# A change to a kernel

A Trainium2 kernel in Tile for eight cores. Each change is traced through the code before it is run; then its result is given, and at the end why.

## The inputs

From the reference program:

~~~python
D_MODEL = 2048
BATCH = 1
SEQ = 256
DEPTH = 2
HEAD_DIM = 128
HA = 8
GA = 2
RA = HA // GA
HB = 8
WIN = 128
BLK = 128
GRID_W = 64
NA_KH = 8
NA_KW = 16
ROT_DIM = HEAD_DIM // 4
ROPE_THETA = 500000.0
D_FF = 5632
CONV_W = 3
EPS = 1e-6
NEG_INF = -1e30
QA_W = HA * HEAD_DIM
KA_W = GA * HEAD_DIM
QB_W = HB * HEAD_DIM
IN_SIZES = (QA_W, KA_W, KA_W, QB_W, QB_W, QB_W, D_MODEL, D_MODEL)
IN_COLS = QA_W + 2 * KA_W + 3 * QB_W + 2 * D_MODEL
kernel_name = "hybrid_window_gqa_neighbourhood_convffn_adaln"
_drawn_inputs = setup_float32
def setup_float32(seed: int = 0) -> dict:
    key = jax.random.key(0)
    ks = jax.random.split(key, 22)
    def nrm(k, shape, scale):
        return jax.random.normal(k, shape, jnp.float32) * scale
    L, D = DEPTH, D_MODEL
    return {
        "x": nrm(ks[0], (BATCH, SEQ, D), 1.0),
        "c": nrm(ks[1], (BATCH, D), 1.0),
        "ada_w": nrm(ks[2], (L, D, 6 * D), 0.5 * D ** -0.5),
        "ada_b": nrm(ks[3], (L, 6 * D), 0.02),
        "norm_mix": 1.0 + nrm(ks[4], (L, D), 0.05),
        "norm_ffn": 1.0 + nrm(ks[5], (L, D), 0.05),
        "w_in": nrm(ks[6], (L, D, IN_COLS), D ** -0.5),
        "qn_a": 1.0 + nrm(ks[7], (L, HEAD_DIM), 0.05),
        "kn_a": 1.0 + nrm(ks[8], (L, HEAD_DIM), 0.05),
        "qn_b": 1.0 + nrm(ks[9], (L, HEAD_DIM), 0.05),
        "kn_b": 1.0 + nrm(ks[10], (L, HEAD_DIM), 0.05),
        "sink_a": nrm(ks[11], (L, HA), 1.0),
        "rel_bias_b": nrm(ks[12], (L, HB, 2 * NA_KH - 1, 2 * NA_KW - 1), 0.5),
        "w_proj_a": nrm(ks[13], (L, QA_W, D), QA_W ** -0.5),
        "w_proj_b": nrm(ks[14], (L, QB_W, D), QB_W ** -0.5),
        "w_out": nrm(ks[15], (L, D, D), D ** -0.5),
        "w_up": nrm(ks[16], (L, D, 2 * D_FF), D ** -0.5),
        "conv_w": nrm(ks[17], (L, CONV_W, 2 * D_FF), CONV_W ** -0.5),
        "conv_b": nrm(ks[18], (L, 2 * D_FF), 0.02),
        "w_down": nrm(ks[19], (L, D_FF, D), D_FF ** -0.5),
    }
def setup_float32(seed=0):
    import zlib
    import numpy as np
    out = dict(_drawn_inputs(seed))
    spreads = {}
    factors = {'norm_mix': 8.0,
     'qn_a': 8.0,
     'kn_a': 8.0,
     'qn_b': 8.0,
     'kn_b': 8.0,
     'sink_a': 8.0,
     'conv_b': 7.016}
    for name, (base, spread) in spreads.items():
        noise = np.random.default_rng([zlib.crc32(name.encode()), seed]).standard_normal(out[name].shape)
        drawn = base * np.exp(spread * noise) if base else spread * noise
        out[name] = __import__('jax').numpy.asarray(drawn.astype(out[name].dtype))
    for name, factor in factors.items():
        out[name] = (out[name] * factor).astype(out[name].dtype)
    return out
def setup_inputs():
    return {k: jnp.asarray(v).astype(jnp.bfloat16) for k, v in setup_float32(0).items()}
~~~

## The kernel

This version passes the check below.

~~~python
from collections import deque
import ml_dtypes
import numpy as np
import concourse.bass as bass
import concourse.tile as tile
from concourse import mybir
A = mybir.AluOpType
AF = mybir.ActivationFunctionType
F32 = mybir.dt.float32
F32R = mybir.dt.float32r
F16 = mybir.dt.float16
U16 = mybir.dt.uint16
BF = mybir.dt.bfloat16
X = mybir.AxisListType.X
ENG = mybir.EngineType
ALL = [list(range(8))]
EPS = 1e-6
NEG = -1e30
FF = 5632
FC = 704
HALF = ((0, 128), (128, 128))
CONV = ((0, 127), (127, 129))
def input_shard_spec():
    c8 = ("core_a", "core_b", "hbm")
    return {
        "norm_mix": (None, c8),
        "norm_ffn": (None, c8),
        "w_proj_a": (None, None, c8),
        "w_proj_b": (None, None, c8),
        "w_out": (None, None, c8),
        "w_down": (None, c8, None),
    }
def _tables():
    p = np.arange(128)
    ident = np.eye(128)
    rot = np.zeros((128, 32))
    for i in range(16):
        rot[i + 16, i] = -1.0
        rot[i, i + 16] = 1.0
    pos = np.arange(256)
    inv = np.float32(500000.0) ** (-np.arange(0, 32, 2, dtype=np.float32) / np.float32(32))
    ang = (pos[None, :].astype(np.float32) * inv[:, None].astype(np.float32)).astype(np.float64)
    trig = np.zeros((2, 32, 2, 256))
    trig[:, :, 0] = 1.0
    for h in range(2):
        trig[0, 16 * h:16 * h + 16, 0] = np.cos(ang)
        trig[0, 16 * h:16 * h + 16, 1] = np.sin(ang)
    k = np.arange(256)
    mask = np.zeros((2, 128, 2, 256))
    for t in range(2):
        q = 255 - (p + 128 * t)
        mask[0, :, t] = np.where(np.abs(q[:, None] - k[None, :]) <= 128, 0.0, NEG)
        start = np.clip(q % 64 - 8, 0, 48)[:, None]
        kc = (k % 64)[None, :]
        mask[1, :, t] = np.where((kc >= start) & (kc < start + 16), 0.0, NEG)
    flag = np.zeros((2, 128, 2))
    flag[0, :, 0] = 1.0
    flag[1, :, 1] = 1.0
    f32 = np.concatenate([ident, rot], axis=1).astype(np.float32)
    b16 = np.concatenate([ident, ident[::-1]], axis=1).astype(ml_dtypes.bfloat16)
    return f32, b16, trig.reshape(2, 32, 512).astype(np.float32), mask.reshape(2, 128, 512).astype(ml_dtypes.bfloat16), \
        flag.astype(np.float32)
def kernel(tc, ins, outs):
    nc = tc.nc
    out = outs[0]
    nc.scalar.preload_act_table_set("natural_log_exp_and_others")
    pid = nc.sync.partition_id()
    apid = nc.scalar.partition_id()
    ppid = nc.tensor.partition_id()
    f_np, b_np, trig_np, mask_np, flag_np = _tables()
    mm = nc.tensor.matmul
    act = nc.scalar.activation
    V = nc.vector
    with tc.sbuf_pool(name="const", bufs=1) as cp, tc.sbuf_pool(name="wts", bufs=1) as wp, \
            tc.sbuf_pool(name="work", bufs=1) as sp, tc.psum_pool(name="ps", bufs=1) as pp, \
            tc.tile_pool(name="dr", bufs=1, space=bass.MemoryType.DRAM) as dp, \
            tc.manual_schedule():
        def bank(tag="a", bufs=5):
            return pp.tile([128, 512], F32, name="pt_" + tag, tag=tag, bufs=bufs)
        def small():
            return bank("s", 2)
        def work(shape, dt, tag, bufs=2):
            return sp.tile(list(shape), dt, name=tag, tag=tag, bufs=bufs)
        def const(shape, dt, name):
            return cp.tile(list(shape), dt, name=name)
        dmas = []
        def load(dst, src, depth=3):
            d = nc.sync.dma_start(out=dst, in_=src)
            if len(dmas) >= depth:
                tc.add_manual_dep(d.ins, dmas[-depth].ins.name,
                                  mybir.DependencyInfo(mybir.DependencyClass.Sync, mybir.DependencyReason.DATA),
                                  reason="queue depth")
            dmas.append(d)
        fillers = deque()
        def fill(n):
            while n > 0 and fillers:
                try:
                    next(fillers[0])
                    n -= 1
                except StopIteration:
                    fillers.popleft()
        def drain(g):
            while g in fillers:
                fill(1)
        def filler(g):
            fillers.append(g)
            return g
        r128 = const([8, 128], BF, "r128")
        rc16 = const([16, 128], BF, "rc16")
        cb = const([128, 256], BF, "cb")
        cf = const([128, 160], F32, "cf")
        r256 = const([16, 256], BF, "r256")
        r704 = work([8, 2, FC], BF, "aT", 1)
        trig = const([32, 2, 256], F32, "trig")
        flag = const([128, 2], F32, "flag")
        maskt = work([128, 512], BF, "PT", 2)
        snk = const([1, 4], BF, "snk")
        tabpad = work([15, 4, 128], BF, "P", 2)
        tabd = dp.tile([15, 4, 128], BF, name="tabd")
        xb = work([128, 2, 256], BF, "P", 2)
        def ada_tile():
            return wp.tile([128, 8, 256], BF, name="ada", tag="ada", bufs=4)
        D = nc.scalar.dma_start
        D(out=rc16[:], in_=ins["c"][0].rearrange("(k p) -> k p", p=128))
        D(out=cb[:], in_=nc.inline_tensor(b_np, name="tab_b")[:, :])
        xs_in = []
        for t in range(2):
            xw = ada_tile()
            xv = xw[:].rearrange("p k c -> p (k c)")
            for h in range(2):
                load(xv[:, 1024 * h:1024 * h + 1024], ins["x"][0, 128 * t:128 * t + 128, 1024 * h:1024 * h + 1024])
            xs_in.append(xv)
        mods = {}
        adaw = {}
        def ada_load(l, parts):
            for part in parts:
                for h in range(2):
                    w = ada_tile()
                    for q in range(2):
                        k0 = 8 * h + 4 * q
                        load(w[:, 4 * q:4 * q + 4, :],
                             ins["ada_w"][l][128 * k0:128 * k0 + 512, bass.ds(pid * 256 + part * 2048, 256)].rearrange(
                                 "(k p) c -> p k c", p=128))
                    adaw[l, part, h] = w
        ada_load(0, (1, 0))
        for l in range(2):
            D(out=r256[6 * l:6 * l + 6, :],
              in_=ins["ada_b"][l].rearrange("(s c) -> s c", s=6)[:, bass.ds(apid * 256, 256)])
        D(out=r256[12:14, :], in_=ins["norm_mix"][:, :])
        D(out=r256[14:16, :], in_=ins["norm_ffn"][:, :])
        D(out=cf[:], in_=nc.inline_tensor(f_np, name="tab_f")[:, :])
        V.memset(tabpad[:], 0.0)
        ones = const([128, 128], F32, "ones")
        onesr = const([128, 128], F32R, "onesr")
        onesb = const([1, 128], BF, "onesb")
        epsc = const([128, 1], F32, "epsc")
        ident16 = const([128, 128], F16, "ident16")
        V.memset(ones[:], 1.0)
        V.tensor_copy(onesr[:], ones[:])
        V.memset(onesb[:], 1.0)
        V.memset(epsc[:], EPS)
        ident, rot = cf[:, 0:128], cf[0:32, 128:160]
        identb, revb = cb[:, 0:128], cb[:, 128:256]
        V.tensor_copy(ident16[:], identb)
        cs = const([128, 16], F32, "cs")
        cr = const([128, 16], F32, "cr")
        csb = const([128, 16, 2], BF, "csb")
        ps = small()
        mm(ps[:, 0:16], rc16[:], identb[0:16, 0:16], start=True, stop=True)
        V.tensor_copy(cr[:], ps[:, 0:16])
        act(cs[:], cr[:], AF.Exp, scale=-1.0)
        act(cs[:], cs[:], AF.Ln, bias=1.0)
        act(cs[:], cs[:], AF.Exp, scale=-1.0)
        V.tensor_tensor(cs[:], cs[:], cr[:], A.mult)
        V.tensor_copy(csb[:, :, 0], cs[:])
        V.tensor_tensor(csb[:, :, 1], cs[:], csb[:, :, 0], A.subtract)
        sq0 = const([128, 2], F32, "sq0")
        junk = work([128, 2, 2048], BF, "H", 2)
        act(junk[:, 0, :], xs_in[0], AF.Square, accum_out=sq0[:, 0:1])
        V.scalar_tensor_tensor(junk[:, 1, :], xs_in[1], 1.0, xs_in[1], A.mult, A.mult, accum_out=sq0[:, 1:2])
        def rows_of(tot, blocks, want_inv=True):
            nb = len(blocks)
            L = work([128, 2], F32, "nl")
            act(L[:, 0:nb], tot, AF.Ln, bias=epsc[:], scale=1.0 / 2048)
            res = []
            for s in (-0.5, 0.5):
                c = work([128, 2], F32, "nc_%d" % (s > 0))
                act(c[:, 0:nb], L[:, 0:nb], AF.Exp, scale=s)
                res.append(c)
            return res
        def bcast(ps, off, col, blocks):
            o = off
            for b, m in enumerate(blocks):
                if m == 1:
                    mm(ps[:, o:o + 1], ones[0:1, :], col[0:1, b:b + 1], start=True, stop=True)
                else:
                    dg = work([128, 128], F32, "diag")
                    V.tensor_scalar(dg[0:m, 0:m], ident[0:m, 0:m], col[0:m, b:b + 1], None, A.mult)
                    mm(ps[:, o:o + m], ones[0:m, :], dg[0:m, 0:m], start=True, stop=True)
                o += m
        pre = work([128, 256], F32, "pre")
        ipre = work([128, 256], F32, "ipre")
        rc, ic = rows_of(sq0[:], (128, 128))
        xT = work([128, 2, 256], F32, "xT")
        g1all = const([128, 8, 4], F32, "g1all")
        def modcol(l):
            if l not in mods:
                mods[l] = work([128, 6, 2], F32, "mod")
            return mods[l]
        def ada_gen(l, part, extra=None):
            mod = modcol(l)
            s = bank("ada", 1)
            n = 0
            for k in range(16):
                w = adaw[l, part, k // 8]
                for j in range(2):
                    mm(s[:, 2 * j:2 * j + 2], w[:, k % 8, 128 * j:128 * j + 128], csb[:, k, :],
                       start=k == 0 and j == 0, stop=k == 15 and j == 1)
                    n += 1
                    if n % 5 == 0:
                        yield
            sv = s[:, 0:4].rearrange("p (j h) -> p j h", h=2)
            V.tensor_tensor(mod[:, part, :], sv[:, :, 0], p256[:, :, 6 * l + part], A.add)
            V.tensor_tensor(mod[:, part, :], sv[:, :, 1], mod[:, part, :], A.add)
            yield
        def gfac(l, part, base):
            g = work([128, 2], F32, "gfac")
            V.tensor_scalar(g[:], modcol(l)[:, part, :], 1.0, None, A.add)
            V.tensor_tensor(g[:], g[:], p256[:, :, base + l], A.mult)
            return g
        def gather(dst, src, sem_pattern="R p f -> S p R f", how="repeat"):
            with tc.collective(replica_groups=ALL, shared_outs=[dst[:]], sems=1) as cc:
                inc = cc.remote_dma_broadcast_einops(dst[:], src[:], remote_sem=cc.sems[0], **{how: sem_pattern})
                cc.wait_inc(cc.sems[0], inc, acquire=[dst[:]])
        psr = small()
        bcast(psr, 0, rc, (128, 128))
        rs0 = work([128, 256], F32, "post", 2)
        V.tensor_copy(rs0[:], psr[:, 0:256])
        V.tensor_scalar(pre[:], rs0[:], 1.0, None, A.min)
        bcast(psr, 256, ic, (128, 128))
        V.tensor_scalar(ipre[:], psr[:, 256:512], 1.0, None, A.max)
        p256 = const([128, 2, 16], F32, "p256")
        ps = small()
        for j in range(2):
            mm(ps[:, 16 * j:16 * j + 16], r256[:, 128 * j:128 * j + 128], identb[0:16, 0:16], start=True, stop=True)
        V.tensor_copy(p256[:].rearrange("p a b -> p (a b)"), ps[:, 0:32])
        for _ in ada_gen(0, 1):
            pass
        xn = []
        for g in range(8):
            if g == 4:
                for _ in ada_gen(0, 0):
                    pass
                g0 = gfac(0, 1, 12)
                gsh = const([128, 4], F32, "gsh")
                V.tensor_copy(gsh[:, 0:2], g0[:])
                V.tensor_copy(gsh[:, 2:4], modcol(0)[:, 0, :])
                gather(g1all, gsh)
            ps = bank()
            for j in range(2):
                for t in range(2):
                    k = 2 * g + j
                    mm(ps[:, 256 * j + 128 * t:256 * j + 128 * t + 128], xs_in[t][:, 128 * k:128 * k + 128], identb,
                       start=True, stop=True)
            if g % 2 == 0:
                xn.append(work([128, 4, 256], F32, "ag", 5))
            V.tensor_tensor(xn[-1][:, 2 * (g % 2):2 * (g % 2) + 2, :], ps[:].rearrange("p (j t) -> p j t", j=2),
                            rs0[:].unsqueeze(1).broadcast_to([128, 2, 256]), A.mult)
        brev = work([128, 4, 2, 256], BF, "ag", 5)
        S = nc.sync.dma_start
        def small_loads():
            for i, n in enumerate(("qn_a", "kn_a", "qn_b", "kn_b")):
                S(out=r128[2 * i:2 * i + 2, :], in_=ins[n][:, :])
            S(out=flag[:], in_=nc.inline_tensor(flag_np, name="tab_flag")[bass.ds(pid // 4, 1)].rearrange("o p f -> (o p) f"))
            S(out=xb[:], in_=ins["x"][0, :, bass.ds(pid * 256, 256)].rearrange("(t p) c -> p t c", p=128))
            for l in range(2):
                S(out=tabpad[:, 2 * l:2 * l + 2, 48:79],
                  in_=ins["rel_bias_b"][l, bass.ds((pid % 4) * 2, 2)].rearrange("h r c -> r h c"))
            S(out=snk[:].rearrange("o (l h) -> o l h", l=2),
              in_=ins["sink_a"][:, bass.ds((pid % 4) * 2, 2)].unsqueeze(0))
            S(out=trig[:].rearrange("p a t -> p (a t)"),
              in_=nc.inline_tensor(trig_np, name="tab_trig")[bass.ds(pid // 4, 1)].rearrange("o p f -> (o p) f"))
            S(out=maskt[:], in_=nc.inline_tensor(mask_np, name="tab_mask")[bass.ds(pid // 4, 1)].rearrange("o p f -> (o p) f"))
            for l in range(2):
                S(out=r704[3 * l:3 * l + 3],
                  in_=ins["conv_w"][l].rearrange("t (h c) -> t h c", h=2)[:, :, bass.ds(pid * FC, FC)])
            S(out=r704[6:8], in_=ins["conv_b"][:, :].rearrange("l (h c) -> l h c", h=2)[:, :, bass.ds(pid * FC, FC)])
            S(out=tabd[:], in_=tabpad[:])
            for i in range(4):
                for rt in range(4):
                    src = bass.AP(tabd.tensor, tabd[:].offset + (4 + rt) * 512 + 128 * i, [[1, 64], [512, 4], [1, 64]])
                    S(out=brev[64 * (rt % 2):64 * (rt % 2) + 64, i, rt // 2, :].rearrange("p (i c) -> p i c", i=4), in_=src)
        koff = [((ppid + 6) // 8) * ((ppid * -1 + 11) // 8), (ppid + 6) // 8]
        def ring(shape):
            return wp.tile(list(shape), BF, name="ring", tag="ring", bufs=12)
        def load_kc(dst, src, nk):
            for h in range(0, nk, 4):
                load(dst[:, h:h + 4, :], src[128 * h:128 * h + 512].rearrange("(k p) c -> p k c", p=128))
        def load_layer(l):
            w = {}
            f, r4 = pid // 4, pid % 4
            W = ins["w_in"][l]
            offs = (pid * 256 + f * 512, f * 1536 + f * r4 * 256 + 1024, f * 2304 + f * r4 * 256 + 1280,
                    pid * 256 + 4608, pid * 256 + 6656)
            for n, o in zip(("q", "k", "v", "ga", "gb"), offs):
                w[n] = ring([128, 16, 256])
                load_kc(w[n], W[:, bass.ds(o, 256)], 16)
            if l == 0:
                small_loads()
            ada_load(l, (2, 3))
            w["pr"] = ring([128, 16, 256])
            for b, n in enumerate(("w_proj_a", "w_proj_b")):
                load_kc(w["pr"][:, 8 * b:8 * b + 8, :], ins[n][l], 8)
            w["o"] = ring([128, 16, 256])
            load_kc(w["o"], ins["w_out"][l], 16)
            ada_load(l, (4,))
            up = []
            for g in range(2):
                for h in range(2):
                    t = ring([128, 16, 256])
                    load_kc(t, ins["w_up"][l][:, bass.ds(pid * FC + h * FF + 256 * g, 256)], 16)
                    up.append(t)
            for kh in range(2):
                t = ring([128, 8, 384])
                for h in range(2):
                    load_kc(t[:, :, 192 * h:192 * h + 192],
                            ins["w_up"][l][1024 * kh:1024 * kh + 1024, bass.ds(pid * FC + h * FF + 512, 192)], 8)
                up.append(t)
            w["up"] = up
            ada_load(l, (5,))
            dn = []
            for i in range(3):
                t = ring([128, 2, 2048])
                for a in range(2):
                    n = 64 if i + a == 3 else 128
                    for c in range(2):
                        load(t[0:n, a, 1024 * c:1024 * c + 1024],
                             ins["w_down"][l][256 * i + 128 * a:256 * i + 128 * a + n, 1024 * c:1024 * c + 1024])
                dn += [t[:, 0, :], t[:, 1, :]]
            w["dn"] = dn
            if l == 0:
                ada_load(1, (1, 0))
            return w
        def send_norm(x, t0, n, g, sh):
            nb = 1 if n <= 128 else 2
            msg = work([128, 2 * n + 2 * nb + 2], U16, "msg", 2)
            sq = work([128, 2, n], F32R, "w1", 4)
            act(sq[:], x[:, :, t0:t0 + n], AF.Square)
            if n % 128:
                V.memset(msg[:, 2 * n:2 * n + 2 * nb].bitcast(F32), 0.0)
            for j in range(2):
                V.scalar_tensor_tensor(msg[:, j * n:j * n + n].bitcast(F16), x[:, j, t0:t0 + n], g[:, j:j + 1], pre[:, t0:t0 + n],
                                       A.mult, A.mult)
            V.tensor_copy(msg[:, 2 * n + 2 * nb:2 * n + 2 * nb + 2].bitcast(F16), sh)
            s = small()
            for b in range(nb):
                m = min(128, n - 128 * b)
                for j in range(2):
                    mm(s[0:m, b:b + 1], sq[:, j, 128 * b:128 * b + m].bitcast(F32), ones[:, 0:1], start=j == 0, stop=j == 1)
            for b in range(nb):
                m = min(128, n - 128 * b)
                V.tensor_copy(msg[0:m, 2 * n + 2 * b:2 * n + 2 * b + 2].bitcast(F32), s[0:m, b:b + 1])
            R = work([128, 8, 2 * n + 2 * nb + 2], U16, "ag", 5)
            gather(R, msg)
            return R
        def recv_norm(R, H, t0, n, npre, nipre):
            nb = 1 if n <= 128 else 2
            blocks = [min(128, n - 128 * b) for b in range(nb)]
            tot = work([128, 2], F32, "tot")
            V.tensor_reduce(tot[:, 0:nb], R[:, :, 2 * n:2 * n + 2 * nb].bitcast(F32).rearrange("p r b -> p b r"), X, A.add)
            shf = work([128, 8, 2], F32, "shf")
            V.tensor_copy(shf[:], R[:, :, 2 * n + 2 * nb:2 * n + 2 * nb + 2].bitcast(F16))
            rc, ic = rows_of(tot[:, 0:nb], blocks)
            psr = small()
            bcast(psr, 0, rc, blocks)
            post = work([128, 256], F32, "post", 2)
            V.tensor_tensor(post[:, 0:n], psr[:, 0:n], ipre[:, t0:t0 + n], A.mult)
            for r in range(8):
                V.tensor_tensor(H[:, 2 * r:2 * r + 2, t0:t0 + n], R[:, r, 0:2 * n].bitcast(F16).rearrange("p (j t) -> p j t", j=2),
                                post[:, 0:n].unsqueeze(1).broadcast_to([128, 2, n]), A.mult)
                for j in range(2):
                    dst = H[:, 2 * r + j, t0:t0 + n]
                    if j:
                        act(dst, dst, AF.Identity, bias=shf[:, r, j:j + 1])
                    else:
                        V.tensor_scalar(dst, dst, shf[:, r, j:j + 1], None, A.add)
            if npre is not None:
                V.tensor_scalar(npre[:, t0:t0 + n], psr[:, 0:n], 1.0, None, A.min)
                ps2 = small()
                bcast(ps2, 0, ic, blocks)
                V.tensor_scalar(nipre[:, t0:t0 + n], ps2[:, 0:n], 1.0, None, A.max)
        def sigmoid(dst, src):
            e = work(src.shape, F32, "w2", 4)
            act(e[:], src, AF.Exp, scale=-1.0)
            act(e[:], e[:], AF.Ln, bias=1.0)
            act(dst, e[:], AF.Exp, scale=-1.0)
        pend = None
        for l in range(2):
            w = load_layer(l)
            H = work([128, 16, 256], F16, "H", 2)
            Qb, Kb = bank(), bank()
            if l == 0:
                HL = work([128, 16, 256], F16, "H", 2)
                for k in range(16):
                    h32 = work([128, 256], F32, "w1", 4)
                    act(h32[:], xn[k // 4][:, k % 4, :], AF.Identity, bias=g1all[:, k // 2, 2 + k % 2:3 + k % 2],
                        scale=g1all[:, k // 2, k % 2:k % 2 + 1])
                    V.tensor_copy(H[:, k, :], h32[:])
                    V.tensor_tensor(HL[:, k, :], h32[:], H[:, k, :], A.subtract)
                    for i in range(2):
                        for bk, wt in ((Qb, w["q"]), (Kb, w["k"])):
                            for s_, src in enumerate((H, HL)):
                                mm(bk[:, 256 * i:256 * i + 256], wt[:, k, 128 * i:128 * i + 128], src[:, k, :],
                                   start=k == 0 and i == 0 and s_ == 0, stop=k == 15 and i == 1 and s_ == 1)
            else:
                npre, nipre = work([128, 256], F32, "pre"), work([128, 256], F32, "ipre")
                for p, (t0, n) in enumerate(CONV):
                    recv_norm(pend[p], H, t0, n, npre, nipre)
                    for k in range(16):
                        for i in range(2):
                            for bk, wt in ((Qb, w["q"]), (Kb, w["k"])):
                                mm(bk[:, 256 * i + t0:256 * i + t0 + n], wt[:, k, 128 * i:128 * i + 128], H[:, k, t0:t0 + n],
                                   start=k == 0 and i == 0 and p == 0, stop=k == 15 and i == 1 and p == 1)
                pre, ipre = npre, nipre
            if l == 0:
                ps = small()
                mm(ps[:, 0:8], r128[:], identb[0:8, 0:8], start=True, stop=True)
                mm(ps[:, 8:12], onesb[0:1, :], snk[:], start=True, stop=True)
                pc = const([128, 12], F32, "pc")
                V.tensor_copy(pc[:], ps[:, 0:12])
                qkg = const([128, 4], F32, "qkg")
                V.tensor_scalar(qkg[:], pc[:, 0:4], flag[:, 0:1], None, A.mult)
                V.scalar_tensor_tensor(qkg[:], pc[:, 4:8], flag[:, 1:2], qkg[:], A.mult, A.add)
                V.tensor_scalar(qkg[:, 0:2], qkg[:, 0:2], float(128 ** -0.5), None, A.mult)
                snkc = const([128, 4], F32, "snkc")
                nflag = const([128, 1], F32, "nflag")
                V.tensor_scalar(nflag[:], flag[:, 1:2], NEG, None, A.mult)
                V.tensor_scalar(snkc[:], pc[:, 8:12], flag[:, 0:1], nflag[:], A.mult, A.add)
                cw = const([128, 11, 8], F32, "cw")
                ps = small()
                for i in range(4):
                    for h in range(2):
                        n = 8 * (2 * i + h)
                        mm(ps[:, n:n + 8], r704[:, h, 128 * i:128 * i + 128], identb[0:8, 0:8], start=True, stop=True)
                mm(ps[:, 64:72], r704[:, 0, 512:640], identb[0:8, 0:8], start=True, stop=True)
                mm(ps[:, 80:88], r704[:, 1, 576:704], identb[0:8, 0:8], start=True, stop=True)
                mm(ps[:, 88:96], r704[:, 1, 448:576], identb[0:8, 0:8], start=True, stop=True)
                mm(ps[0:64, 72:80], r704[:, 0, 640:704], identb[0:8, 0:8], start=True, stop=True)
                cwf = cw[:].rearrange("p a b -> p (a b)")
                V.tensor_copy(cwf[:, 0:72], ps[:, 0:72])
                V.tensor_copy(cwf[:, 80:88], ps[:, 80:88])
                V.tensor_copy(cwf[0:64, 72:80], ps[0:64, 72:80])
                V.tensor_copy(cwf[64:128, 72:80], ps[64:128, 88:96])
                ps = bank()
                for j in range(2):
                    for t in range(2):
                        mm(ps[:, 256 * j + 128 * t:256 * j + 128 * t + 128], xb[:, t, 128 * j:128 * j + 128], identb,
                           start=True, stop=True)
                act(xT[:].rearrange("p j t -> p (j t)"), ps[:], AF.Copy)
                bmask = const([128, 4, 2, 256], BF, "bmask")
                for i in range(4):
                    V.scalar_tensor_tensor(bmask[:, i].rearrange("p t k -> p (t k)"), brev[:, i].rearrange("p t k -> p (t k)"),
                                           flag[:, 1:2], maskt[:], A.mult, A.add)
            v = work([128, 2, 256], F16, "v", 1)
            G = [work([128, 2, 256], F16, "gate%d" % j, 1) for j in range(2)]
            def v_gen():
                ps = bank()
                for k in range(16):
                    for t in range(2):
                        mm(ps[:, 256 * t:256 * t + 256], H[:, k, 128 * t:128 * t + 128], w["v"][:, k, :],
                           start=k == 0 and t == 0, stop=k == 15 and t == 1)
                        yield
                V.tensor_copy(v[:].rearrange("p t c -> p (t c)"), ps[:])
                yield
            def gate_gen(j):
                ps = bank()
                for k in range(16):
                    for b, n in enumerate(("ga", "gb")):
                        mm(ps[:, 256 * b:256 * b + 256], w[n][:, k, 128 * j:128 * j + 128], H[:, k, :],
                           start=k == 0 and b == 0, stop=k == 15 and b == 1)
                        yield
                sigmoid(G[j][:].rearrange("p b t -> p (b t)"), ps[:])
                yield
            vg = filler(v_gen())
            for j in range(2):
                filler(gate_gen(j))
            for part in (2, 3, 4):
                filler(ada_gen(l, part))
            def qk_ss(bk):
                sq = work([128, 512], F32R, "w2", 4)
                act(sq[:], bk[:], AF.Square)
                return sq
            def qk_norm(bk, s2, c):
                rr = work([128, 512], F32, "w2", 4)
                act(rr[:], s2[:], AF.Ln, bias=epsc[:], scale=1.0 / 128)
                act(rr[:], rr[:], AF.Exp, scale=-0.5)
                qn = work([128, 512], F32, "qn", 2)
                V.scalar_tensor_tensor(qn[:], bk[:], qkg[:, c:c + 1], rr[:], A.mult, A.mult)
                return qn
            def qk_rot(qn, s3):
                q3 = qn[0:32].rearrange("p (h t) -> p h t", h=2)
                t = work([32, 2, 256], F32, "w2", 4)
                bc = lambda a: a.unsqueeze(1).broadcast_to([32, 2, 256])
                V.tensor_tensor(t[:], s3[0:32].rearrange("p (h t) -> p h t", h=2), bc(trig[:, 1, :]), A.mult)
                V.tensor_tensor(q3, q3, bc(trig[:, 0, :]), A.mult)
                V.tensor_tensor(q3, q3, t[:], A.add)
                qh = work([128, 512], F16, "qh", 2)
                V.tensor_copy(qh[:], qn[:])
                ql = None
                if l == 0:
                    ql = work([128, 512], F16, "ql", 2)
                    V.tensor_tensor(ql[:], qn[:], qh[:], A.subtract)
                return qh, ql
            sqs = [qk_ss(Qb), qk_ss(Kb)]
            fill(5)
            ss = []
            for i in range(2):
                s = small()
                mm(s[:], onesr[:], sqs[i][:], start=True, stop=True)
                ss.append(s)
                fill(4)
            qns = [qk_norm(Qb, ss[0], l), qk_norm(Kb, ss[1], 2 + l)]
            fill(14)
            qk = []
            for i in range(2):
                s = small()
                mm(s[0:32, :], rot, qns[i][0:32, :], start=True, stop=True)
                fill(8)
                qk.append(qk_rot(qns[i], s))
            drain(vg)
            (qh, ql), (kh, kl) = qk
            fill(14)
            prods = [(qh, kh)] if l else [(qh, kh), (qh, kl), (ql, kh)]
            def scores(t):
                S = bank()
                for i in range(2):
                    dst = S[:, 256 * i:256 * i + 256]
                    mm(dst, revb, bmask[:, 2 * l + i, 1 - t, :], start=True, stop=False)
                    for z, (a_, b_) in enumerate(prods):
                        mm(dst, a_[:, 256 * i + 128 * t:256 * i + 128 * t + 128], b_[:, bass.ds(koff[i] * 256, 256)],
                           start=False, stop=z == len(prods) - 1)
                m = work([128, 2], F32, "mx")
                V.tensor_reduce(m[:], S[:].rearrange("p (t k) -> p t k", t=2), X, A.max)
                V.tensor_tensor(m[:], m[:], snkc[:, 2 * l:2 * l + 2], A.max)
                nm = work([128, 2], F32, "nm")
                V.tensor_scalar(nm[:], m[:], -1.0, None, A.mult)
                es = work([128, 2], F32, "es")
                V.tensor_tensor(es[:], snkc[:, 2 * l:2 * l + 2], m[:], A.subtract)
                sm = work([128, 2], F32, "sm")
                P = work([128, 512], F16, "P")
                for i in range(2):
                    act(P[:, 256 * i:256 * i + 256], S[:, 256 * i:256 * i + 256], AF.Exp, bias=nm[:, i:i + 1],
                        accum_out=sm[:, i:i + 1])
                act(es[:], es[:], AF.Exp)
                V.tensor_tensor(sm[:], sm[:], es[:], A.add)
                V.reciprocal(sm[:], sm[:])
                for i in range(2):
                    V.tensor_scalar(P[:, 256 * i:256 * i + 256], P[:, 256 * i:256 * i + 256], sm[:, i:i + 1], None, A.mult)
                return P
            def transp(P):
                ps = bank()
                for i in range(2):
                    for kt in range(2):
                        c = 256 * i + 128 * kt
                        mm(ps[:, c:c + 128], P[:, c:c + 128], ident16[:], start=True, stop=True)
                PT = work([128, 512], F16, "PT", 2)
                V.tensor_copy(PT[:], ps[:])
                return PT
            def attend(PT):
                ps = bank()
                for i in range(2):
                    for kt in range(2):
                        mm(ps[:, 128 * i:128 * i + 128], v[:, kt, bass.ds(koff[i] * 128, 128)],
                           PT[:, 256 * i + 128 * kt:256 * i + 128 * kt + 128], start=kt == 0, stop=kt == 1)
                o = work([128, 256], F16, "snd", 2)
                V.tensor_copy(o[:], ps[:, 0:256])
                O = work([128, 8, 256], F16, "ag", 5)
                gather(O, o)
                return O
            P0 = scores(0)
            fill(4)
            P1 = scores(1)
            fill(14)
            T0 = transp(P0)
            fill(6)
            O = [attend(T0)]
            T1 = transp(P1)
            fill(6)
            O.append(attend(T1))
            fill(12)
            M = []
            for t in range(2):
                m = work([128, 2, 128], F16, "snd", 2)
                for j in range(2):
                    ps = bank()
                    for b in range(2):
                        for q in range(8):
                            mm(ps[:, 128 * b:128 * b + 128], w["pr"][:, 8 * b + q, 128 * j:128 * j + 128],
                               O[t][:, 4 * b + q // 2, 128 * (q % 2):128 * (q % 2) + 128], start=q == 0, stop=q == 7)
                    y = work([128, 2, 128], F32, "w1", 4)
                    V.tensor_tensor(y[:], ps[:, 0:256].rearrange("p (b t) -> p b t", b=2), G[j][:, :, 128 * t:128 * t + 128],
                                    A.mult)
                    V.tensor_tensor(m[:, j, :], y[:, 0, :], y[:, 1, :], A.add)
                r = work([128, 8, 256], F16, "ag", 5)
                gather(r, m[:].rearrange("p j t -> p (j t)"))
                M.append(r)
            fill(1000)
            g2 = gfac(l, 4, 14)
            x1 = work([128, 2, 256], F32, "xT")
            HF = []
            for t, (t0, n) in enumerate(HALF):
                ps = bank()
                for k in range(16):
                    for j in range(2):
                        mm(ps[:, 128 * j:128 * j + 128], w["o"][:, k, 128 * j:128 * j + 128],
                           M[t][:, k // 2, 128 * (k % 2):128 * (k % 2) + 128], start=k == 0 and j == 0,
                           stop=k == 15 and j == 1)
                for j in range(2):
                    V.scalar_tensor_tensor(x1[:, j, t0:t0 + n], ps[:, 128 * j:128 * j + 128], modcol(l)[:, 2, j:j + 1],
                                           xT[:, j, t0:t0 + n], A.mult, A.add)
                HF.append(send_norm(x1, t0, n, g2, modcol(l)[:, 3, :]))
            filler(ada_gen(l, 5))
            fill(1000)
            H2 = work([128, 16, 256], F16, "H", 2)
            npre, nipre = work([128, 256], F32, "pre"), work([128, 256], F32, "ipre")
            aT = work([128, 6, 256], BF, "aT", 1)
            def conv(src, ch, d):
                tap = lambda z: cw[:, ch, 3 * l + z:3 * l + z + 1]
                act(d, src, AF.Identity, bias=cw[:, ch, 6 + l:7 + l], scale=tap(1))
                V.scalar_tensor_tensor(d[:, 1:256], src[:, 0:255], tap(0), d[:, 1:256], A.mult, A.add)
                V.scalar_tensor_tensor(d[:, 0:255], src[:, 1:256], tap(2), d[:, 0:255], A.mult, A.add)
            def silu(src, m):
                sg = work([128, 256], F32, "w1", 4)
                act(sg[0:m], src, AF.Exp, scale=-1.0)
                act(sg[0:m], sg[0:m], AF.Ln, bias=1.0)
                act(sg[0:m], sg[0:m], AF.Exp, scale=-1.0)
                V.tensor_tensor(sg[0:m], sg[0:m], src, A.mult)
                return sg
            def gated(ps, i):
                cv = work([128, 2, 256], F32, "w2", 4)
                for h in range(2):
                    conv(ps[:, 256 * h:256 * h + 256], 2 * i + h, cv[:, h, :])
                sg = silu(cv[:, 0, :], 128)
                V.tensor_tensor(aT[:, i, :], sg[:], cv[:, 1, :], A.mult)
            bks = [bank(), bank()]
            for t, (t0, n) in enumerate(HALF):
                recv_norm(HF[t], H2, t0, n, npre, nipre)
                for k in range(16):
                    for i, ps in enumerate(bks):
                        for h in range(2):
                            c = 256 * h + t0
                            mm(ps[:, c:c + n], w["up"][h][:, k, 128 * i:128 * i + 128], H2[:, k, t0:t0 + n],
                               start=k == 0 and h == 0 and t == 0, stop=k == 15 and h == 1 and t == 1)
            for i, ps in enumerate(bks):
                gated(ps, i)
            for i in range(2):
                ps = bank()
                for h in range(2):
                    for k in range(16):
                        mm(ps[:, 256 * h:256 * h + 256], w["up"][2 + h][:, k, 128 * i:128 * i + 128], H2[:, k, :],
                           start=k == 0, stop=k == 15)
                gated(ps, 2 + i)
            ps, psc = bank(), bank()
            for q in range(3):
                dst = ps[:, 256 * q:256 * q + 256] if q < 2 else psc[:, 0:256]
                for k in range(16):
                    mm(dst, w["up"][4 + k // 8][:, k % 8, 128 * q:128 * q + 128], H2[:, k, :], start=k == 0, stop=k == 15)
            cab = work([128, 2, 256], F32, "w2", 4)
            cc_ = work([128, 2, 256], F32, "w2", 4)
            conv(ps[:, 0:256], 8, cab[:, 0, :])
            conv(ps[:, 256:512], 9, cab[:, 1, :])
            sa = silu(cab[:, 0, :], 128)
            sb = silu(cab[0:64, 1, :], 64)
            conv(psc[:, 0:256], 10, cc_[:, 0, :])
            vt = work([128, 256], F32, "w1", 4)
            V.tensor_copy(vt[0:64], cab[64:128, 1, :])
            V.tensor_copy(vt[64:128], cc_[0:64, 0, :])
            V.tensor_copy(cc_[0:64, 1, :], cc_[64:128, 0, :])
            V.tensor_tensor(aT[:, 4, :], sa[:], vt[:], A.mult)
            V.tensor_tensor(aT[0:64, 5, :], sb[0:64], cc_[0:64, 1, :], A.mult)
            pre, ipre = npre, nipre
            x2 = work([128, 2, 256], F32, "xT")
            xT = x2
            if l == 0:
                for part in (1, 0):
                    filler(ada_gen(1, part))
                fill(1000)
                g3 = gfac(1, 1, 12)
                Ds = []
                def down(t):
                    t0, n = CONV[t]
                    Dt = work([128, 8, 2 * n], BF, "ag", 5)
                    def part(ps, r, ks):
                        for k in ks:
                            m = 128 if k < 5 else 64
                            for j in range(2):
                                mm(ps[:, n * j:n * j + n], w["dn"][k][0:m, 256 * r + 128 * j:256 * r + 128 * j + 128],
                                   aT[0:m, k, t0:t0 + n], start=k == 0 and j == 0, stop=k == 5 and j == 1)
                        if ks[-1] == 5:
                            if r % 2:
                                act(Dt[:, r, :], ps[:, 0:2 * n], AF.Copy)
                            else:
                                V.tensor_copy(Dt[:, r, :], ps[:, 0:2 * n])
                    lead = 4 if t == 0 else 0
                    bks = [bank() for _ in range(lead)]
                    for r in range(lead):
                        part(bks[r], r, (0, 1, 2, 3))
                    for r in range(8):
                        if r < lead:
                            part(bks[r], r, (4, 5))
                        else:
                            part(bank(), r, range(6))
                        yield
                    E = work([128, 8, 2 * n], BF, "ag", 5)
                    gather(E, Dt, "R p S f -> S p R f", "rearrange")
                    Ds.append(E)
                def finish(t):
                    t0, n = CONV[t]
                    ps = bank()
                    for r in range(8):
                        mm(ps[:, 0:2 * n], identb, Ds[t][:, r, :], start=r == 0, stop=r == 7)
                    for j in range(2):
                        V.scalar_tensor_tensor(x2[:, j, t0:t0 + n], ps[:, n * j:n * j + n], modcol(l)[:, 5, j:j + 1],
                                               x1[:, j, t0:t0 + n], A.mult, A.add)
                    return send_norm(x2, t0, n, g3, modcol(1)[:, 0, :])
                for _ in down(0):
                    pass
                for i, _ in enumerate(down(1)):
                    if i == 6:
                        pend = [finish(0)]
                pend.append(finish(1))
            else:
                Es = []
                for j in range(2):
                    Dt = work([128, 8, 256], BF, "ag", 5)
                    bks = [bank() for _ in range(4)]
                    for ks in ((0, 1, 2, 3), (4, 5)):
                        for i, ps in enumerate(bks):
                            for k in ks:
                                m = 128 if k < 5 else 64
                                for z in range(2):
                                    c = 256 * (2 * i + z) + 128 * j
                                    mm(ps[:, 256 * z:256 * z + 256], w["dn"][k][0:m, c:c + 128], aT[0:m, k, :],
                                       start=k == 0 and z == 0, stop=k == 5 and z == 1)
                            if ks[-1] == 5:
                                dst = Dt[:, 2 * i:2 * i + 2, :].rearrange("p a t -> p (a t)")
                                if i % 2:
                                    act(dst, ps[:], AF.Copy)
                                else:
                                    V.tensor_copy(dst, ps[:])
                    E = work([128, 8, 256], BF, "ag", 5)
                    gather(E, Dt, "R p S f -> S p R f", "rearrange")
                    Es.append(E)
                for j in range(2):
                    ps = bank()
                    for r in range(8):
                        mm(ps[:, 0:256], identb, Es[j][:, r, :], start=r == 0, stop=r == 7)
                    V.scalar_tensor_tensor(x2[:, j, :], ps[:, 0:256], modcol(l)[:, 5, j:j + 1], x1[:, j, :], A.mult, A.add)
                    ps = bank()
                    for t in range(2):
                        mm(ps[:, 128 * t:128 * t + 128], x2[:, j, 128 * t:128 * t + 128], ident, start=True, stop=True)
                    fin = work([128, 256], BF, "snd", 2)
                    V.tensor_copy(fin[:], ps[:, 0:256])
                    F = work([128, 8, 256], BF, "ag", 5)
                    gather(F, fin)
                    for t in range(2):
                        nc.sync.dma_start(
                            out=out[0, 128 * t:128 * t + 128, :].rearrange("p (r j c) -> p r j c", r=8, j=2)[:, :, j, :],
                            in_=F[:, :, 128 * t:128 * t + 128])
~~~

## The check

Each version is built for the chip and then run in the instruction-level simulator with its race detector on. The run must end, and the outputs must be finite and agree with the reference within bounds. A version can fail by a data race, a semaphore race, a deadlock, NaN or inf, wrong values, a read of memory that it has not written, or a refusal by the build. The simulator fills memory that was never written with NaN and refuses most reads of bytes that still belong to an earlier tile. Tile gives a tile its slot at its first write; tiles of one tag take their slots in the order in which the code first writes them, while other ready work may be reordered; a deadlock over slots is found when the kernel is built.

## Change 1, to the kernel above

~~~diff
--- before.py
+++ after.py
@@ -84,7 +84,7 @@
         def const(shape, dt, name):
             return cp.tile(list(shape), dt, name=name)
         dmas = []
-        def load(dst, src, depth=3):
+        def load(dst, src, depth=4):
             d = nc.sync.dma_start(out=dst, in_=src)
             if len(dmas) >= depth:
                 tc.add_manual_dep(d.ins, dmas[-depth].ins.name,
@@ -305,15 +305,16 @@
             for n, o in zip(("q", "k", "v", "ga", "gb"), offs):
                 w[n] = ring([128, 16, 256])
                 load_kc(w[n], W[:, bass.ds(o, 256)], 16)
+                if n in ("v", "gb"):
+                    ada_load(l, (2,) if n == "v" else (3,))
             if l == 0:
                 small_loads()
-            ada_load(l, (2, 3))
             w["pr"] = ring([128, 16, 256])
             for b, n in enumerate(("w_proj_a", "w_proj_b")):
                 load_kc(w["pr"][:, 8 * b:8 * b + 8, :], ins[n][l], 8)
             w["o"] = ring([128, 16, 256])
             load_kc(w["o"], ins["w_out"][l], 16)
-            ada_load(l, (4,))
+            ada_load(l, (4, 5))
             up = []
             for g in range(2):
                 for h in range(2):
@@ -327,7 +328,6 @@
                             ins["w_up"][l][1024 * kh:1024 * kh + 1024, bass.ds(pid * FC + h * FF + 512, 192)], 8)
                 up.append(t)
             w["up"] = up
-            ada_load(l, (5,))
             dn = []
             for i in range(3):
                 t = ring([128, 2, 2048])
@@ -482,9 +482,9 @@
                 sigmoid(G[j][:].rearrange("p b t -> p (b t)"), ps[:])
                 yield
             vg = filler(v_gen())
-            for j in range(2):
-                filler(gate_gen(j))
-            for part in (2, 3, 4):
+            filler(ada_gen(l, 2))
+            gg = [filler(gate_gen(j)) for j in range(2)]
+            for part in (3, 4):
                 filler(ada_gen(l, part))
             def qk_ss(bk):
                 sq = work([128, 512], F32R, "w2", 4)
@@ -587,7 +587,8 @@
             T1 = transp(P1)
             fill(6)
             O.append(attend(T1))
-            fill(12)
+            for g in gg:
+                drain(g)
             M = []
             for t in range(2):
                 m = work([128, 2, 128], F16, "snd", 2)
~~~

### Trace

1. Hunks in order.
 - `load`: the default `depth` goes from 3 to 4, so each load waits on `dmas[-4]`. It touches the SP queue and no tile shape.
 - `load_layer`: ada part 2 is loaded after `v` and part 3 after `gb`. Both now come before `small_loads()`. Tag `ada`, 4 slots.
 - `load_layer`: `ada_load(l, (4, 5))` comes after `w["o"]`, and the later `ada_load(l, (5,))` before `dn` is gone.
 - Fillers: `ada_gen(l, 2)` moves ahead of the two gates, which are now kept in `gg`.
 - Before `M`: `fill(12)` becomes `drain(g)` for each gate.

2. Depth. Trip by hand: loads 0 to 3 carry no dependence, load 4 waits on load 0, load 5 on load 1. The edges always point backwards on the same queue, so the chain has no cycle. Could four in flight let a consumer read early? The edge only throttles; each consumer has its own dependence on the tile that it reads, which Tile tracks from the accesses. `small_loads` already issues about thirty DMAs on that queue without this depth edge, so nothing rests on a count of three.

3. Ada slots at the start. First writes: `xs_in[0]`, `xs_in[1]`, part 1 h0 and h1 (four slots full), then part 0 h0 and h1. Part 0 is read at `g == 4`, while `xs_in` is read until g = 7. The slots of part 1, freed by `ada_gen(0, 1)`, therefore serve part 0. None of these lines changes.

4. Part 2 of layer 0, now between `v` and `ga`. Which tiles must go first? The two of part 0 (last read in `ada_gen(0, 0)` at g = 4) or the two of `xs_in` (last read by the transposes at g = 7). Those matmuls need only loads that are earlier on SP, plus `r256`, `cb` and `rc16` from the ACT queue. So part 2 gets slots without any need for `ga` or `gb`, and part 3 gets the other two. Neither waits on `small_loads`. In the other direction, `small_loads` now stands behind parts 2 and 3, and it feeds `trig`, `flag`, `brev` and `xb`. The release of `xs_in` comes from `V.tensor_tensor(xn[-1]...` and matmuls, and none of these reads a tile of `small_loads`. This closes on the g loop.

5. Parts 4 and 5 after `w["o"]`. Now all four slots hold parts 2 and 3, so part 4 waits for the last read of `ada_gen(0, 2)` and part 5 for that of `ada_gen(0, 3)`. SP is held there, with `up`, `dn` and `ada_load(1, (1, 0))` behind it. Does any PE work ahead of `ada_gen(0, 3)` need a load behind part 5? PE order up to it:
 - Q/K matmuls: `w["q"]`, `w["k"]`, loaded.
 - v and the gates: `w["v"]`, `w["ga"]`, `w["gb"]`, loaded.
 - scores, transposes and attends: tiles of `small_loads`, loaded.
 - `M`: `w["pr"]`, loaded before part 4.
 The rest of `ada_gen(0, 3)` and then `ada_gen(0, 4)` run in `fill(1000)`. The latter needs part 4, which is ahead of part 5 and waits only on gen 2. `w["o"]` is ahead too. The first use of `w["up"]` is after `fill(1000)`. No cycle; the cost is later `up` loads.

6. The gathers sit between those PE steps. Could one be stuck behind the held SP queue? The unchanged tail already holds SP: `ada_load(1, (1, 0))` needs the slots of part 5, whose reader `ada_gen(0, 5)` comes after the gathers of `O`, `M` and `HF`. Thus in the version before the change those gathers already had to advance while SP was held. The engine that issues them is not printed; the new hold is of the same kind, at an earlier load.

7. End of layer 0 and layer 1. `ada_load(1, (1, 0))`: part 1 takes the slots of part 4, freed by `ada_gen(0, 4)`, and part 0 those of part 5, freed by `ada_gen(0, 5)`, which reads a part loaded long before. Then in layer 1, parts 2 and 3, after `v` and `gb`, need the slots held by (1,1) and (1,0). Their readers run in `fill(1000)` before `down`, needing no layer 1 load. Parts 4 and 5 repeat step 5 with l = 1; after it no further ada tile is written. The read `adaw[l, 5, k // 8]` has its entry from the new call.

8. Ring slots: 12 for 5 + 2 + 6 + 3 = 16 tiles per layer, in the same relative order. Tile 13 (the second `kh`) needs one of `q`, `k` or `v` free. All of those are read before `up` is used.

9. Filler steps. `v_gen` takes 32 matmul steps and one copy step, 33; a gate takes 33; `ada_gen` takes 6 yields in the matmuls and a last one, 7. Before the change the fills up to `M` sum to 5+8+14+16+14+4+14+6+6+12 = 99 = 3·33, so the gates ended exactly there. Now the list before `M` needs 33+7+66 = 106, and the fills without the last give 87. Suspicion: `G[j]` read unwritten?
 - After 27 steps, the first `fill(8)` ends v (6) and gives ada 2 two.
 - The second gives ada 2 five and gate 0 three. `drain(vg)` finds it already popped.
 - `fill(14)`: gate 0 at 17. `fill(4)`: 21. `fill(14)`: 33, gate 1 at 2. Two `fill(6)`: gate 1 at 14.
 - `drain(gg[0])`: absent, returns. `drain(gg[1])`: 19 steps, then the exhausted generator is popped and the same `fill(1)` gives one step to `ada_gen(l, 3)`.
 The sigmoid into `G[1]` is issued in step 33, ahead of the `M` multiply. `v` is copied before `attend`. Closed by `while g in fillers`.

10. `ada_gen(l, 2)` on PE is early: its matmuls come near the rotation matmuls. Its operands are part 2 (loaded after `v`), `csb` and `p256`, all written. It writes `mod[:, 2, :]`, whose first reader is the x1 update. On VectorE its two adds stand before `qk_rot` of i = 1. They wait for matmuls that PE issues after the rotation matmul already queued, so they end without any later VectorE result.

11. PSUM. Tag `ada` has one bank: gen 2 finishes and is read by its adds before gen 3 writes, as PE reaches gen 3 after gate 1. Tag `a`, five banks: at the latest point gate 1 is open with the transpose bank and the attend bank in use. Q and K banks were released by `qk_norm`, v by its copy, and gate 0 by its first Exp. No release there depends on a later matmul. Gate accumulation marks a start only at `k == 0 and b == 0` in its own bank; the PSUM page of the Trainium skill says that such a start clears a bank's bits, and no other group shares that bank.

12. SBUF tags. `w2` (four slots) sees the same tiles; the sigmoid's `e` of gate 0 comes after both `rr` and both `t`, whose readers were issued earlier. `nl`, `mod` and `gfac` keep their order. No tile grows, so no space sum arises, and no new operand form appears.

13. Forecast. The riskiest new access is the load of part 5 ahead of `up`, with SP held until `ada_gen(l, 3)`. It closes because `fill(1000)` precedes the first read of `w["up"]` and everything before that is loaded ahead of part 5. The drain covers the seven extra steps exactly where a count would have fallen short. The expected outcome is a pass; the remaining doubt is how the builder assigns slots.

Verdict before the run: it passes the check (chance of passing: 90 in 100).

### Result

The version passed the check.

## Why change 1 passed

A near version read memory that it had not written, or went out of bounds:

~~~text
concourse.bass_interp.WorkerFailure: Worker process crashed during simulation: 1 (exit code 1), 2 (exit code 1), 3 (exit code 1), 4 (exit code 1), 5 (exit code 1), 6 (exit code 1), 7 (exit code 1), 8 (exit code 1)
Worker 1 raised RuntimeError: Attempt to read data for sbuf tensor gate1_736 (id: 109) accessed memory that's uninitialized
(The other workers' errors are in this exception's `raised`, and on stderr.)
~~~

From that version to this one:

~~~diff
--- before.py
+++ after.py
@@ -484,6 +484,5 @@
             vg = filler(v_gen())
             filler(ada_gen(l, 2))
-            for j in range(2):
-                filler(gate_gen(j))
+            gg = [filler(gate_gen(j)) for j in range(2)]
             for part in (3, 4):
                 filler(ada_gen(l, part))
@@ -589,5 +588,6 @@
             fill(6)
             O.append(attend(T1))
-            fill(12)
+            for g in gg:
+                drain(g)
             M = []
             for t in range(2):
~~~

The place most likely to break is the read of `G[j]` in the `M` loop. `gate_gen` writes `G[j]` only in its last step, through `sigmoid`, so that step must be issued before the multiply.

From the code, `v_gen` and each gate take 33 steps, and the fills up to `M` sum to 99. With `ada_gen(l, 2)` between `v_gen` and the gates, 33 + 7 + 33 + 33 = 106 steps are needed.

The near version has that order but keeps `fill(12)`. After 99 steps, gate 1 is at 26 of 33: it has issued 26 of its 32 matmuls and no `sigmoid`. The `M` loop then reads a tile that nothing has written, and the message names it: `gate1_736`, uninitialized. Gate 0 is complete at that point, which fits the message naming gate 1.

This version replaces the count with `drain(g)` for each gate. `while g in fillers` cannot end until the generator is exhausted, so both `sigmoid` calls come before the reads. In the first kernel the reads were protected by 99 = 3·33 with nothing queued between `v_gen` and the gates.

The moved ada loads hold up too: everything that precedes `ada_gen(l, 3)` on the tensor engine is loaded ahead of part 5.

On a chip. No chip run of this version is shown, and a pass in the simulator leaves that open.

The trace in hindsight. The forecast was right. Step 9 decided it: 99 steps before the change, 106 needed, 87 without the last fill, and 19 remaining steps of gate 1 taken by the drain. All of these recount correctly.

Step 4 is false in saying the matmuls need only earlier SP loads "plus `r256`, `cb` and `rc16` from the ACT queue". `cf` is needed as well, because `bcast` scales `ident`, a view of `cf`, to form `rs0`, whose multiplies free the transpose banks. `cf` is also on the ACT queue, so the conclusion stands. The release of `xs_in` also waits for the two sums of squares written through `junk`, which step 4 leaves out; they read no tile of `small_loads`.

Step 5 names "later `up` loads" as the cost, and the code does not bear that out. Before the change `up` already stood behind part 4, which waited for `ada_gen(0, 2)`, and the 99 steps left all of that generator to `fill(1000)` after `M`. So the hold of SP across the gathers of `O` and `M`, which step 6 calls new, was there before, at the load of part 4.

Step 6 rested on the unprinted engine of the gathers and on comparison with the earlier code. The pass settles that doubt for the simulator only; the doubt over slot assignment is settled by the build, where a deadlock over slots is found.

To carry over. When a generator is inserted ahead of others in a queue advanced by fixed step counts, recount the steps up to each first read of what the later generators write. A drain on the producing generator removes the dependence on the count.
